# A change to a kernel

A Trainium2 kernel in raw Bass for eight cores. Each change is traced through the code before it is run; then its result is given, and at the end why.

## The inputs

From the reference program:

~~~python
D_MODEL = 2048
BATCH = 1
SEQ = 256
DEPTH = 1
NSA_HEADS = 16
NSA_KV_HEADS = 4
NSA_Q_PER_KV = NSA_HEADS // NSA_KV_HEADS
NSA_HEAD_DIM = 128
CMP_BLOCK = 32
CMP_STRIDE = 16
SLC_BLOCK = 64
SLC_TOP = 16
WINDOW = 512
Q_BLOCK = 128
ROPE_THETA = 500000.0
ROPE_DIM = NSA_HEAD_DIM // 4
SSM_D_INNER = D_MODEL
SSM_HEAD_DIM = 64
SSM_HEADS = SSM_D_INNER // SSM_HEAD_DIM
SSM_GROUPS = 4
SSM_HEADS_PER_GROUP = SSM_HEADS // SSM_GROUPS
SSM_STATE = 128
SSM_CONV = 4
SSM_CHUNK = 128
SSM_CONV_CH = SSM_D_INNER + 2 * SSM_GROUPS * SSM_STATE
PEER_HEADS = 8
PEER_N_KEYS = 128
PEER_N_EXPERTS = PEER_N_KEYS * PEER_N_KEYS
PEER_D_KEY = 256
PEER_TOPK = 16
TOKEN_BLOCK = 128
Q_COLS = NSA_HEADS * NSA_HEAD_DIM
KV_COLS = 3 * 2 * NSA_KV_HEADS * NSA_HEAD_DIM
NSA_GATE_COLS = 3 * NSA_HEADS
Z_COLS = SSM_D_INNER
XBC_COLS = SSM_CONV_CH
DT_COLS = SSM_HEADS
MERGE_COLS = 2 * D_MODEL
IN_SIZES = (Q_COLS, KV_COLS, NSA_GATE_COLS, Z_COLS, XBC_COLS, DT_COLS, MERGE_COLS)
EPS = 1e-6
~~~

The reference program's inputs, by name, type and shape, before any split over the cores:

~~~text
x: float32 [1, 256, 2048]
attn_norm: float32 [1, 2048]
w_in: float32 [1, 2048, 14416]
gate_bias: float32 [1, 2, 2048]
nsa_cmp_pos: float32 [1, 2, 32, 128]
nsa_cmp_w1: float32 [1, 2, 4096, 128]
nsa_cmp_b1: float32 [1, 2, 128]
nsa_cmp_w2: float32 [1, 2, 128, 128]
ssm_conv_w: float32 [1, 4, 3072]
ssm_conv_b: float32 [1, 3072]
ssm_dt_bias: float32 [1, 32]
ssm_a_log: float32 [1, 32]
ssm_d: float32 [1, 32]
ssm_norm: float32 [1, 2048]
w_branch_nsa: float32 [1, 2048, 2048]
w_branch_ssm: float32 [1, 2048, 2048]
w_out: float32 [1, 2048, 2048]
ffn_norm: float32 [1, 2048]
peer_w_q: float32 [1, 2048, 2048]
peer_sub_keys: float32 [1, 8, 2, 128, 128]
peer_u: float32 [1, 16384, 2048]
peer_v: float32 [1, 16384, 2048]
final_norm: float32 [2048]
~~~

## The kernel

This version passes the check below. Parts that the changes do not touch are left out, as marked.

~~~python
from contextlib import ExitStack
import numpy as np
import concourse.bass as bass
from concourse import mybir
from concourse.alu_op_type import AluOpType as ALU
ACT = mybir.ActivationFunctionType
AX = mybir.AxisListType
F32 = mybir.dt.float32
F32R = mybir.dt.float32r
U32 = mybir.dt.uint32
I32 = mybir.dt.int32
I16 = mybir.dt.int16
# ... lines 13 to 15 left out
D = 2048
KT = D // P
S = 256
ST = S // P
OWN = S // CORES
OWN_AT = S - OWN
J = P // OWN
COLS = D // J
EPS = 1e-6
NEG = -1e30
FLOOR = -3.0e38
HEADS, GROUPS, HD = 16, 4, 128
R = HEADS // GROUPS
SCALE = HD ** -0.5
CB, CS = 32, 16
NC = S // CS - CB // CS + 1
GN = GROUPS * NC
ROPE = HD // 4
THETA = 500000.0
SH, SHG, SPD = 32, 8, 64
CONV = 4
X_T, B_T = 16, 4
PH, NKEY, TOPK = 8, 128, 16
PASSES = PH // J
EXPERTS = PASSES * TOPK
PIECE = 2048
# ... lines 42 to 47 stand in the diff
EQUALS = 4
PICKS = 16
PARTS = 3
AFTER_X = 10
C_IDENT, C_ONES, C_TRI, C_SAME, C_IOTA = 0, P, 2 * P, 3 * P, 4 * P
C_END = C_IOTA + 16
T_MASK, T_CB, T_C01, T_TRI, T_QCOS, T_QSIN = 0, S, S + NC, S + 2 * NC, S + 2 * NC + ST * OWN, \
    S + 2 * NC + ST * OWN + ROPE // 2
T_END = T_QSIN + ROPE // 2
V_AN, V_CW, V_CBI, V_B1, V_POS, V_DTB, V_AL, V_D, V_W2 = 0, 16, 112, 136, 138, 202, 234, 266, 298
V_END = V_W2 + 2 * P
GIVEN = (V_END + T_END + 15) // 16 * 16
O_SN, O_FFN, O_FIN = range(3)
def stream_order():
    of = lambda kind, n=KT: [(kind, i) for i in range(n)]
    def spread_over(heavy, light):
        out, taken = [], 0
        for n, piece in enumerate(heavy):
            upto = (n + 1) * len(light) // len(heavy)
            out += [piece] + light[taken:upto]
# ... lines 68 to 86 left out
def core_tables(core):
# ... lines 88 to 97 left out
    for st in range(ST):
# ... lines 99 to 103 left out
    key_table = np.concatenate([np.tile(np.cos(ang), (2, 1)), np.concatenate([-np.sin(ang), np.sin(ang)])], axis=1)
# ... lines 105 to 108 left out
class Steps:
    def __init__(self, eng, sem):
        self.eng, self.sem, self.n = eng, sem, 0
    def mark(self, ins):
        self.n += 1
        ins.then_inc(self.sem, 1)
    def wait(self):
        self.eng.wait_ge(self.sem, self.n)
    def __call__(self, ins):
        self.mark(ins)
# ... lines 119 to 122 left out
def build(nc, a):
    with ExitStack() as ctx:
        def sb(name, n, dt=F32, stack=ctx):
            return stack.enter_context(nc.sbuf_tensor(name + "_sb", [P, n], dt))
        def sem(name):
            return ctx.enter_context(nc.semaphore(name))
        with ExitStack() as as_rounded:
            ring_lo = sb("ring_lo", SLOTS * PIECE, F32R, as_rounded)
            h_hi = sb("h_hi", KT * S, F32R, as_rounded)
            w_hi = sb("w_hi", 2 * PIECE, F32R, as_rounded)
            h_lo = sb("h_lo", KT * S, F32R, as_rounded)
        ring = sb("ring", SLOTS * PIECE)
        late = sb("late", KT * S)
        equal = [sb(f"equal{n}", 2 * PIECE, BF16) for n in range(EQUALS)]
        h_end = sb("h_end", KT * 64)
        tok = sb("tok", ST * D)
        kT = sb("kT", KT * S)
        mT = sb("mT", ST * SH * OWN)
        vtok = sb("vtok", ST * 2 * 512)
        bT = kT[:, 0:B_T * S]
        conv_buf = sb("conv_buf", 2 * S)
        xs_buf = sb("xs_buf", 2 * S)
        c_T = sb("c_T", GROUPS * OWN)
        q_row, z_row, g0_row, g1_row, sq_row = (sb(n, COLS) for n in ("q_row", "z_row", "g0_row", "g1_row", "sq_row"))
        c_pre = q_row[:, 0:S]
        qT = sb("qT", 512)
        oT = qT
        late_rows = late[:, 0:4 * COLS]
        x2_row, h2_row, fT = (late[:, n * COLS:(n + 1) * COLS] for n in (4, 5, 6))
        kc, vc = sb("kc", GN), sb("vc", GROUPS * HD)
        dtT = conv_buf[:, 0:S]
        hid_row, hid = xs_buf[:, 0:P], xs_buf[:, P:P + 2 * GN]
        const, given = sb("const", C_END), sb("given", GIVEN)
        par, table = given[:, 0:V_END], given[:, V_END:V_END + T_END]
        dt_s = sb("dt_s", 64 * 9)
        key_table, blocks = sb("key_table", 2 * S), sb("blocks", P)
        stat = sb("stat", 160)
        own_x = sb("own_x", COLS)
        pick = g0_row
        id_f, id_low, weight = sb("id_f", EXPERTS), sb("id_low", EXPERTS), sb("weight", EXPERTS)
        rest, count = sb("rest", 2 * EXPERTS), sb("count", EXPERTS)
        v_rows = sb("v_rows", EXPERTS, I32)
        parts = sb("parts", PARTS * EXPERTS, BF16)
# ... lines 166 to 172 stand in the diff
        iota16 = const[:, C_IOTA:C_IOTA + 16]
        own_eye = ident[:, P - OWN:P]
        own_tri = table[:, T_TRI:T_TRI + ST * OWN]
        def own_par(k):
            return late_rows[:, k * COLS:(k + 1) * COLS]
        def slot_ap(n, width=PIECE):
            at = (n % SLOTS) * PIECE
            return ring[:, at:at + width]
        bias_rows = {"mg0": g0_row[0:J, :], "mg1": g1_row[0:J, :]}
        norm_rows = late[0:J, 4 * COLS:7 * COLS]
        own_sums = tok[:, 0:SH * OWN]
        placed = [tok[:, 2048:2048 + CB * GN], vtok[:, 0:CB * GN]]
        probs = [tok[:, b * 512:(b + 1) * 512] for b in range(2)]
        probs_T = [tok[:, 1024 + b * 512:1024 + (b + 1) * 512] for b in range(2)]
        cmp_probs, cmp_probs_T = tok[:, 2048:2048 + GN], tok[:, 2112:2112 + GROUPS * P]
        def sq_pair(c):
            return kT[:, c * 1024:c * 1024 + 512]
        def rot_tmp(n):
            return tok[0:ROPE, (n % 2) * 512:(n % 2 + 1) * 512]
        h_rep = kT[:, 0:D]
        top = kT[:, D:2 * D]
        sub_keys = vtok
        ids_diag = [tok[:, s * 2048:(s + 1) * 2048] for s in range(PASSES)]
        ids_all = mT[:, 0:EXPERTS * P // 2].bitcast(I16)
        unread = top.bitcast(BF16)
        landed = [sem(f"landed{k}") for k in range(SLOTS)]
        gathered = [sem(f"gathered{k}") for k in range(SLOTS)]
# ... lines 200 to 202 left out
        v_step, a_step = sem("v_step"), sem("a_step")
        x_in = [sem(f"x_in{c}") for c in range(4)]
        E = {}
        def ev(name):
            if name not in E:
                E[name] = sem(name)
            return E[name]
# ... lines 210 to 212 left out
        def lo_ap(n):
            at = (n % SLOTS) * PIECE
            return ring_lo[:, at:at + PIECE]
        def hi_of(m):
            return w_hi[:, (m % 2) * PIECE:(m % 2 + 1) * PIECE]
# ... lines 218 to 223 left out
        gathers = [("u", e) for e in range(LEAD)]
        for e in range(EXPERTS):
            gathers.append(("v", e))
            if e + LEAD < EXPERTS:
                gathers.append(("u", e + LEAD))
        def pick_ap(e):
            return pick[:, (e % PICKS) * OWN:(e % PICKS + 1) * OWN]
        def share_ap(e):
            return shares[:, (e % 4) * PARTS * OWN:(e % 4 + 1) * PARTS * OWN]
        def sum_ap(e):
            return bank[2 + e // 5][:, (e % 5) * PARTS * OWN:(e % 5 + 1) * PARTS * OWN]
        def gather_no(kind, e):
            return N_STREAM + gathers.index((kind, e))
        def gather_round(n):
            return (n - N_STREAM) // SLOTS + 1
        @block.sync
        def _(sp):
            for c in range(4):
                sp.dma_start(tok[:, c * 1024:(c + 1) * 1024], a["x_T"][c]).then_inc(x_in[c], 16)
            for n, (kind, i) in enumerate(STREAM):
                if n >= SLOTS:
                    sp.wait_ge(piece_used, n - SLOTS + 1)
# ... lines 246 to 253 stand in the diff
                pe.wait_ge(landed[n % SLOTS], 16 * (n // SLOTS + 1))
            def wait_bank_read(o):
                if 2 <= o < FIRST_OUT["b"] + 2:
                    pe.wait_ge(tile_kept, o - 1)
                elif o >= 2:
                    pe.wait_ge(ev("conv"), o - 1 - FIRST_OUT["b"])
            def feature_tile(n, kind, i):
                o, m = out_of(kind, i), HEAVY.index((kind, i))
                hi, lo = hi_of(m), lo_ap(n)
                wait_bank_read(o)
                pe.wait_ge(hi_ready, m + 1)
                for part, (w, x) in enumerate(((hi, h_hi), (hi, h_lo), (lo, h_hi))):
                    if m == 0 and part == 1:
                        pe.wait_ge(ev("h_lo"), 4)
                    if part == 2:
                        pe.wait_ge(lo_ready, m + 1)
                    for k in range(KT):
                        if m == 0 and part == 0 and k % 4 == 0:
                            pe.wait_ge(ev("h_hi"), k // 4 + 1)
# ... lines 273 to 297 left out
            def own_piece(n, kind, i, lhs, per=1):
                b, w, cols = own_bank(kind), slot_ap(n), COLS // per
# ... lines 300 to 328 left out
            def c_piece(n, i):
                b, w = own_bank("c"), slot_ap(n)
# ... lines 331 to 340 left out
            def small_piece(n):
                w = slot_ap(n)
# ... lines 343 to 354 left out
            def w1_piece(n, m):
                w = slot_ap(n)
# ... lines 357 to 464 left out
            def ssm_out():
# ... lines 466 to 468 left out
                for h in range(SHG):
                    for st in range(ST):
                        for g in range(GROUPS):
                            head = g * SHG + h
                            mm = pe.matmul(bank[7][g * OWN:(g + 1) * OWN, h * SPD:(h + 1) * SPD],
                                           mT[:, st * SH * OWN + head * OWN:st * SH * OWN + (head + 1) * OWN],
                                           tok[:, st * D + head * SPD:st * D + (head + 1) * SPD],
# ... lines 476 to 564 left out
            turn_rows(h2_row, bank[4], ev("yn_turned"))
# ... lines 566 to 575 left out
            join_rows(stat[:, 0:1], bank[6], ev("x2_sum"))
            pe.wait_ge(ev("h2_ready"), 1)
            turn_rows(h2_row, bank[4], ev("h2_turned"))
# ... lines 579 to 588 left out
            for s, kind in enumerate(("wqa", "wqb")):
                for i in range(8):
# ... lines 591 to 593 left out
                    if (kind, i) == ("wqa", 3):
                        for j in range(J):
                            rows = slice(j * OWN, (j + 1) * OWN)
                            pe.matmul(bank[(0, 1, 6, 7)[j]][:, :], same[rows, :], h2_row[rows, :], start=True, stop=True)\
# ... lines 598 to 605 left out
                for c in range(2):
                    for j in range(J):
                        at = ((s * J + j) * 2 + c) * NKEY
                        mm = pe.matmul(bank[5][j * OWN:(j + 1) * OWN, c * NKEY:(c + 1) * NKEY],
                                       qT[:, c * P + j * OWN:c * P + (j + 1) * OWN], sub_keys[:, at:at + NKEY],
                                       start=True, stop=True)
                mm.then_inc(ev("key_scores"), 1)
            pe.wait_ge(ev("h_rep_kept"), J)
            for j in range(J):
                for h in range(2):
                    pe.matmul(bank[h][j * OWN:(j + 1) * OWN, 0:S], ident[:, j * OWN:(j + 1) * OWN],
                              x2_row[:, h * S:(h + 1) * S], start=True, stop=False)
            def push(e):
                pe.wait_ge(ev("equal_made"), e - PLAIN + 1)
                pe.wait_ge(ev("shares_made"), e - PLAIN + 1)
                if e >= PLAIN + 4:
                    pe.wait_ge(ev("picked"), e - 3)
                for later in range(e, SHARED):
                    mm = pe.matmul(sum_ap(later), equal[e % EQUALS][:, (later - e) * P:(later - e + 1) * P], share_ap(e),
                                   start=(e == PLAIN and later % 5 == 0), stop=True, skip_group_check=True)
                mm.then_inc(ev("pushed"), 1)
            def add_rows(e):
                n = gather_no("v", e)
                pe.wait_ge(gathered[n % SLOTS], 16 * gather_round(n))
# ... lines 630 to 635 stand in the diff
                mm.then_inc(ev("v_used"), 1)
            add_rows(0)
            spread_ids(1)
            add_rows(1)
            add_rows(2)
            push(PLAIN)
            add_rows(3)
            push(PLAIN + 1)
            add_rows(4)
            push(PLAIN + 2)
            for e in range(PLAIN, EXPERTS - 1):
                if e + 3 < SHARED:
                    push(e + 3)
# ... lines 649 to 655 stand in the diff
                    mm = pe.matmul(bank[q // 2][j * OWN:(j + 1) * OWN, (q % 2) * P:(q % 2 + 1) * P],
                                   pick_ap(e), slot_ap(gather_no("v", e))[:, at:at + P],
                                   start=False, stop=(q % 2 == 1))
                mm.then_inc(ev("quarter_done"), 1)
            def join_half(h):
                pe.wait_ge(ev("x3_sq"), h + 1)
                mm = pe.matmul(bank[6][:, 0:1], same, stat[:, 80 + h:81 + h], start=(h == 0), stop=(h == 1))
                if h == 1:
                    mm.then_inc(ev("x3_sum"), 1)
            pe.wait_ge(ev("picked"), EXPERTS)
            for q in range(QUARTERS):
                last_quarter(q)
            join_half(0)
            join_half(1)
        @block.gpsimd
        def _(pool):
            pool.memset(ones, 1.0).then_inc(ev("shapes_made"), 1)
            pool.wait_ge(ev("shapes_made"), 1)
            pool.affine_select(ident, ones, pattern=[[-1, P]], compare_op=ALU.is_equal, fill=0.0, base=0,
                               channel_multiplier=1).then_inc(ev("shapes_made"), 1)
# ... lines 676 to 679 left out
            pool.wait_ge(ev("sq_ready"), 4)
            pool.dma_start(blocks[0:J, :], a["blocks"]).then_inc(ev("bias_in"), 16)
            for n, kind in enumerate(bias_rows):
                pool.dma_start(bias_rows[kind], a["row_par"][:, n * COLS:(n + 1) * COLS]).then_inc(ev("bias_in"), 16)
            for c in range(4):
                pool.wait_ge(ev("h_ready"), c + 1)
                pool.tensor_copy(h_end[:, c * 256:(c + 1) * 256].rearrange("p (k t) -> p k t", k=4),
                                 tok[:, c * 1024:(c + 1) * 1024].rearrange("p (k t) -> p k t", k=4)[:, :, S - 64:S])\
                    .then_inc(ev("h_end"), 1)
            wait_used(pool, "x", X_T - 1)
            pool.dma_start(norm_rows, a["row_par"][:, 2 * COLS:]).then_inc(ev("norms_in"), 16)
            pool.wait_ge(ev("m_ready"), ST)
            pool.dma_start(sub_keys[:, :], a["sub_keys"]).then_inc(ev("sub_keys_in"), 16)
            for m, (kind, e) in enumerate(gathers):
                n = N_STREAM + m
                if kind == "u" and e % TOPK == 0:
                    pool.wait_ge(ev("expert_ready"), e // TOPK + 1)
                if m < SLOTS:
                    pool.wait_ge(piece_used, n - SLOTS + 1)
# ... lines 699 to 714 stand in the diff
                                            bass.IndirectOffsetOnAxis(ap=v_rows[:, e:e + 1], axis=0),
                                            bounds_check=NKEY * NKEY - 1, oob_is_err=False)\
                        .then_inc(gathered[n % SLOTS], 16)
                else:
                    pool.indirect_dma_start(slot_ap(n), None, a["peer_" + kind],
                                            bass.IndirectOffsetOnAxis(ap=expert[:, e:e + 1], axis=0))\
                        .then_inc(gathered[n % SLOTS], 16)
        @block.scalar
        def _(act):
            st = Steps(act, a_step)
            act.dma_start(given[:, :], a["given"]).then_inc(ev("given_in"), 16)
            def copy(out, x):
                return act.activation(out, x, ACT.Copy)
            def root(src, count):
                act.wait_ge(ev(src), count)
                act.activation(stat[:, 2:3], stat[:, 1:2], ACT.Sqrt).then_inc(ev(src + "_root"), 1)
            for c in range(4):
                act.wait_ge(x_in[c], 16)
                act.activation(kT[:, c * 1024:(c + 1) * 1024], tok[:, c * 1024:(c + 1) * 1024], ACT.Square)\
# ... lines 734 to 736 left out
            act.activation(mT[:, S:2 * S], mT[:, 0:S], ACT.Sqrt).then_inc(ev("x_root"), 1)
            def split_hi(m):
                n = AT[HEAVY[m]]
                act.wait_ge(landed[n % SLOTS], 16 * (n // SLOTS + 1))
                if m >= 2:
                    wait_used(act, *HEAVY[m - 2])
                copy(hi_of(m), slot_ap(n)).then_inc(hi_ready, 1)
# ... lines 744 to 778 left out
            def exp_scores(g):
                act.wait_ge(ev("scored"), g + 1)
                for b in range(2):
                    part = probs[g % 2][:, b * S:(b + 1) * S]
                    act.activation(part, part, ACT.Exp, bias=stat[:, 16 + g * 2 + b:17 + g * 2 + b],
                                   accum_out=stat[:, 32 + g * 2 + b:33 + g * 2 + b]).then_inc(ev("exps"), 1)
# ... lines 785 to 796 left out
            for n, (kind, i) in enumerate(STREAM[:AT["bs", 0]]):
# ... lines 798 to 820 left out
                if (kind, i) == ("slck", 1):
                    act.wait_ge(ev("dt_in"), 1)
                    act.activation(dt_s[:, 192:256], dt_s[:, 128:192], ACT.Exp, scale=-1.0).then_inc(ev("dt_exp"), 1)
# ... lines 824 to 834 left out
                elif (kind, i) == ("wink", 2):
                    act.wait_ge(ev("hid_turned"), 1)
                    for c in range(2):
                        act.activation(hid[:, c * GN:(c + 1) * GN], bank[6][:, c * 64:c * 64 + GN], ACT.Gelu,
                                       bias=par[:, V_B1 + c:V_B1 + c + 1]).then_inc(ev("hid_ready"), 1)
# ... lines 840 to 846 left out
                elif (kind, i) == ("v", 7):
                    act.wait_ge(ev("cmp_scored"), 1)
                    for g in range(GROUPS):
                        part = cmp_probs[:, g * NC:(g + 1) * NC]
                        act.activation(part, part, ACT.Exp, bias=stat[:, 48 + g:49 + g],
                                       accum_out=stat[:, 56 + g:57 + g]).then_inc(ev("cmp_exps"), 1)
# ... lines 853 to 882 left out
            root("y_var", 1)
# ... lines 884 to 888 left out
            root("x2_var", 1)
# ... lines 890 to 900 left out
            for s, kind in enumerate(("wqa", "wqb")):
# ... lines 902 to 907 left out
                if s == 0:
                    act.wait_ge(ev("choice_in"), 1)
                    act.activation(choice_gate[:, 0:TOPK], choice_gate[:, 0:TOPK], ACT.Exp).then_inc(ev("choice_exp"), 1)
                    keep_ids(0)
            def act_of(e):
                act.wait_ge(ev("u_used"), e + 1)
                act.activation(act_row[:, e:e + 1], dot[:, e:e + 1], ACT.Gelu).then_inc(ev("acted"), 1)
            def weight_parts(e):
# ... lines 916 to 918 left out
                act.wait_ge(ev("gates_kept"), e // TOPK + 1)
                st(act.activation(left[0], act_row[:, e:e + 1], ACT.Copy, scale=choice_gate[:, e:e + 1]))
                for n in range(PARTS - 1):
                    st(copy(part(n), left[n]))
                    st(act.activation(left[n + 1], part(n), ACT.Identity, bias=left[n], scale=-1.0))
                copy(part(PARTS - 1), left[PARTS - 1]).then_inc(ev("parts_ready"), 1)
            def count_equal(e):
                act.wait_ge(ev("equal_made"), e - PLAIN + 1)
                n = (SHARED - e) * P
                act.activation(unread[:, 0:n], equal[e % EQUALS][:, 0:n], ACT.Copy, accum_out=count[:, e:e + 1])\
                   .then_inc(ev("counted"), 1)
            def weigh(e):
                act_of(e)
                if PLAIN <= e < SHARED:
                    weight_parts(e)
            for e in range(4):
                weigh(e)
            act.wait_ge(ev("choice_in"), 2)
            act.activation(choice_gate[:, TOPK:2 * TOPK], choice_gate[:, TOPK:2 * TOPK], ACT.Exp)\
               .then_inc(ev("choice_exp"), 1)
            keep_ids(1)
            for e in range(4, PLAIN + 2):
                weigh(e)
# ... lines 942 to 953 stand in the diff
            def inverse_root(var, root, tmp, out):
                st(v.reciprocal(out, root))
                st(v.tensor_tensor(tmp, out, out, ALU.mult))
                st(v.tensor_tensor(tmp, tmp, var, ALU.mult))
                st(v.tensor_scalar(tmp, tmp, -0.5, 1.5, ALU.mult, ALU.add))
                st(v.tensor_tensor(out, out, tmp, ALU.mult))
            def row_rstd(total, n, name):
                v.tensor_scalar(stat[:, 1:2], total, 1.0 / n, EPS, ALU.mult, ALU.add).then_inc(ev(name), 1)
                v.wait_ge(ev(name), 1)
                v.wait_ge(ev(name + "_root"), 1)
                inverse_root(stat[:, 1:2], stat[:, 2:3], stat[:, 3:4], stat[:, 4:5])
            v.memset(hid_row[:, :], 0.0).then_inc(ev("hid_cleared"), 1)
            v.wait_ge(ev("shapes_made"), 2)
            st(v.tensor_reduce(same[:, 0:OWN], ident.rearrange("p (j t) -> p t j", j=J), AX.X, ALU.add))
            v.tensor_copy(same[:, OWN:P].rearrange("p (j t) -> p j t", j=J - 1),
                          same[:, 0:OWN].unsqueeze(1).broadcast_to([P, J - 1, OWN])).then_inc(ev("same_made"), 1)
            for c in range(4):
                v.wait_ge(ev("sq_ready"), c + 1)
                v.tensor_tensor(sq_pair(c), sq_pair(c), kT[:, c * 1024 + 512:(c + 1) * 1024], ALU.add)\
# ... lines 973 to 975 left out
                for k in range(4 * c, 4 * c + 4):
                    st.mark(v.tensor_scalar(tok[:, k * S:(k + 1) * S], tok[:, k * S:(k + 1) * S],
# ... lines 978 to 980 left out
            v.tensor_scalar(mT[:, 0:S], bank[7][:, 0:S], 1.0 / D, EPS, ALU.mult, ALU.add).then_inc(ev("x_var"), 1)
# ... lines 982 to 989 left out
            def split_lo(m):
                n = AT[HEAVY[m]]
                v.wait_ge(hi_ready, m + 1)
                v.tensor_tensor(lo_ap(n), slot_ap(n), hi_of(m).bitcast(F32), ALU.subtract).then_inc(lo_ready, 1)
# ... lines 994 to 1004 left out
            def dt_bias():
                v.wait_ge(ev("dt_turned"), 1)
                st(v.tensor_tensor(by_tile(dt), by_tile(bank[4][:, 0:64]),
                                   par[:, V_DTB:V_DTB + SH].unsqueeze(1).broadcast_to([P, ST, SH]), ALU.add))
                st(v.tensor_scalar(s_, dt, -1.0, None, ALU.mult))
                v.tensor_tensor(mag, dt, s_, ALU.max).then_inc(ev("dt_in"), 1)
            def softplus():
                v.wait_ge(ev("dt_exp"), 2)
                st(v.tensor_scalar(s_, u, 2.0, None, ALU.add))
# ... lines 1014 to 1016 left out
                st(v.tensor_scalar(acc, s2, 1.0 / 17, 1.0 / 15, ALU.mult, ALU.add))
                for k in (13, 11, 9, 7, 5, 3, 1):
                    st(v.tensor_tensor(acc, acc, s2, ALU.mult))
                    st(v.tensor_scalar(acc, acc, 1.0 / k, None, ALU.add))
                st.mark(v.tensor_tensor(acc, acc, s_, ALU.mult))
                st.mark(v.tensor_scalar(dt, dt, 0.0, None, ALU.max))
                st(v.tensor_scalar(neg_a, neg_a, -1.0, None, ALU.mult))
                st(v.scalar_tensor_tensor(dt, acc, 2.0, dt, ALU.mult, ALU.add))
# ... lines 1025 to 1037 left out
            def segments():
                v.wait_ge(ev("own_acs"), 1)
                for t in range(ST):
                    for half in range(2):
                        h0 = half * SH // 2
                        at = t * SH * OWN + half * 512
                        st.mark(v.tensor_tensor(
# ... lines 1045 to 1055 left out
            def rope_k(n):
# ... lines 1057 to 1071 left out
                st.mark(v.tensor_tensor(two(other), two(other), over(key_table[0:ROPE, S:2 * S]), ALU.mult))
                st(v.tensor_tensor(two(k), two(k), over(key_table[0:ROPE, 0:S]), ALU.mult))
                v.tensor_tensor(k, k, other, ALU.add).then_inc(ev("k_roped"), 1)
            def place(c):
# ... lines 1076 to 1082 left out
                for r in range(CB // CS):
                    pos = par[:, V_POS + c * CB + r * CS:V_POS + c * CB + (r + 1) * CS]
                    for g in range(GROUPS):
                        ins = v.tensor_tensor(out[:, r * CS:(r + 1) * CS, g, :], chunks[:, :, g, r:r + NC],
                                              pos.unsqueeze(2).broadcast_to([P, CS, NC]), ALU.add)
                ins.then_inc(ev("placed"), 1)
            def rope_q():
# ... lines 1090 to 1094 left out
                tmp = sq_row[:, 0:4 * R * half].rearrange("p (n r d) -> p n r d", n=4, r=R)
                cos, sin = (table[:, c:c + half].unsqueeze(1).broadcast_to([P, R, half]) for c in (T_QCOS, T_QSIN))
                for n, (x, f) in enumerate(((x1, cos), (x2, sin), (x2, cos), (x1, sin))):
                    st.mark(v.tensor_tensor(tmp[:, n], x, f, ALU.mult))
                st.wait()
                st.mark(v.tensor_tensor(x1, tmp[:, 0], tmp[:, 1], ALU.subtract))
                v.tensor_tensor(x2, tmp[:, 2], tmp[:, 3], ALU.add).then_inc(ev("q_roped"), 1)
# ... lines 1102 to 1106 left out
            def cmp_score():
                v.wait_ge(ev("cmp_scores"), 1)
                c3 = cmp_probs.rearrange("p (g n) -> p g n", g=GROUPS)
                st(v.scalar_tensor_tensor(c3, bank[7][:, 0:GN].rearrange("p (g n) -> p g n", g=GROUPS), SCALE,
                                          table[:, T_CB:T_CB + NC].unsqueeze(1).broadcast_to([P, GROUPS, NC]),
                                          ALU.mult, ALU.add))
                v.tensor_reduce(stat[:, 48:52], c3, AX.X, ALU.max, negate=True).then_inc(ev("cmp_scored"), 1)
            def cmp_prob():
# ... lines 1115 to 1117 left out
                st(v.reciprocal(stat[:, 64:68], stat[:, 56:60]))
                st(v.tensor_tensor(stat[:, 64:68], stat[:, 64:68],
                                   gate[:, 0:12].rearrange("p (g b) -> p b g", b=3)[:, 0], ALU.mult))
                st(v.tensor_tensor(c3, c3, table[:, T_C01:T_C01 + NC].unsqueeze(1).broadcast_to([P, GROUPS, NC]), ALU.mult))
                v.tensor_tensor(c3, c3, stat[:, 64:68].unsqueeze(2).broadcast_to([P, GROUPS, NC]), ALU.mult)\
                 .then_inc(ev("cmp_probs"), 1)
            def score(g):
# ... lines 1125 to 1128 left out
                st(v.scalar_tensor_tensor(p3, bank[4 + g % 2][:, :].rearrange("p (b s) -> p b s", b=2), SCALE,
                                          table[:, T_MASK:T_MASK + S].unsqueeze(1).broadcast_to([P, 2, S]),
                                          ALU.mult, ALU.add))
                v.tensor_reduce(stat[:, 16 + 2 * g:18 + 2 * g], p3, AX.X, ALU.max, negate=True).then_inc(ev("scored"), 1)
            def prob(g):
                v.wait_ge(ev("exps"), 2 * g + 2)
                w = stat[:, 72 + 2 * g:74 + 2 * g]
                st(v.reciprocal(w, stat[:, 32 + 2 * g:34 + 2 * g]))
# ... lines 1137 to 1139 left out
            def conv(tile, n, o):
# ... lines 1141 to 1147 left out
                st(v.tensor_scalar(out, u[:, 0:S], w(CONV - 1), par[:, V_CBI + tile:V_CBI + tile + 1], ALU.mult, ALU.add))
                for back in range(1, CONV):
                    ins = v.scalar_tensor_tensor(out[:, back:S], u[:, 0:S - back], w(CONV - 1 - back), out[:, back:S],
                                                 ALU.mult, ALU.add)
# ... lines 1152 to 1154 left out
            def conv_c():
                v.wait_ge(ev("c_turned"), 1)
                for g in range(GROUPS):
# ... lines 1158 to 1160 left out
                    st(v.tensor_scalar(out, bank[4][:, at:at + OWN], w(CONV - 1), par[:, V_CBI + tile:V_CBI + tile + 1],
                                       ALU.mult, ALU.add))
                    for back in range(1, CONV):
                        st(v.scalar_tensor_tensor(out, bank[4][:, at - back:at - back + OWN], w(CONV - 1 - back), out,
                                                  ALU.mult, ALU.add))
                v.nop().then_inc(ev("c_conv"), 1)
                v.nop().then_inc(ev("c_conv_in"), 1)
            def mixing():
# ... lines 1169 to 1176 left out
                st.mark(v.tensor_tensor(heads(skip, 0), own_eye.unsqueeze(1).broadcast_to([P, SH, OWN]),
                                        par[:, V_D:V_D + SH].unsqueeze(2).broadcast_to([P, SH, OWN]), ALU.mult))
                for t in range(ST):
                    m = mT[:, t * SH * OWN:(t + 1) * SH * OWN].rearrange("p (g h t) -> p g h t", g=GROUPS, h=SHG)
                    ins = v.tensor_tensor(m, m, cb[:, t * P:(t + 1) * P].rearrange("p (g t) -> p g t", g=GROUPS)
# ... lines 1182 to 1186 left out
                last = mT[:, (ST - 1) * SH * OWN:ST * SH * OWN]
                v.tensor_tensor(last, last, skip, ALU.add).then_inc(ev("m_ready"), 1)
# ... lines 1189 to 1246 left out
            st(v.tensor_tensor_reduce(out=sq_row[:, :], in0=z_row[:, :], in1=z_row[:, :], scale=1.0, scalar=0.0,
                                      op0=ALU.mult, op1=ALU.add, accum_out=stat[:, 0:1]))
            row_rstd(stat[:, 0:1], COLS, "y_var")
            v.wait_ge(ev("norm_kept"), 3)
            v.scalar_tensor_tensor(h2_row, z_row[:, :], stat[:, 4:5], own_par(O_SN), ALU.mult, ALU.mult)\
# ... lines 1252 to 1256 left out
            v.tensor_tensor(g1_row[:, :], g1_row[:, :], g0_row[:, :], ALU.add).then_inc(ev("merged"), 1)
            wait_product(v, "wo")
            v.wait_ge(ev("own_x_kept"), 1)
            v.tensor_tensor(x2_row, own_bank("wo")[:, :], own_x[:, :], ALU.add).then_inc(ev("x2_ready"), 1)
            v.wait_ge(ev("x2_ready"), 1)
            v.tensor_tensor_reduce(out=sq_row[:, :], in0=x2_row, in1=x2_row, scale=1.0, scalar=0.0,
                                   op0=ALU.mult, op1=ALU.add, accum_out=stat[:, 0:1]).then_inc(ev("x2_sq"), 1)
            v.wait_ge(ev("x2_sum"), 1)
            row_rstd(bank[6][:, 0:1], D, "x2_var")
            v.scalar_tensor_tensor(h2_row, x2_row, stat[:, 4:5], own_par(O_FFN), ALU.mult, ALU.mult)\
# ... lines 1267 to 1272 left out
            paf, pbf = top[:, 1696:1712], top[:, 1712:1728]
            key0, key1, total = top[:, 1728:1744], top[:, 1744:1760], top[:, 1760:1761]
            mat = lambda x: x.rearrange("p (k a) -> p k a", k=TOPK)
            rows = lambda x: x.unsqueeze(2).broadcast_to([P, TOPK, TOPK])
            cols = lambda x: x.unsqueeze(1).broadcast_to([P, TOPK, TOPK])
            def best_keys(s):
# ... lines 1279 to 1284 left out
                for x, y, val, at in halves:
                    st.mark(v.max(val[:, 0:8], x))
                st.wait()
                v.nop(nofuse=True)
                for x, y, val, at in halves:
                    st.mark(v.max_index(at[:, 0:8], val[:, 0:8], x))
                    st.mark(v.match_replace(y, val[:, 0:8], x, FLOOR))
                st.wait()
                v.nop(nofuse=True)
                for x, y, val, at in halves:
                    st.mark(v.max(val[:, 8:16], y))
                st.wait()
                v.nop(nofuse=True)
                for x, y, val, at in halves:
                    st.mark(v.max_index(at[:, 8:16], val[:, 8:16], y))
                st.wait()
                v.nop(nofuse=True)
            def best_pairs():
                st.apart(v.tensor_tensor(mat(cand), rows(sv[:, 0:16]), cols(sv[:, 16:32]), ALU.add))
                st.mark(v.tensor_copy(sif, si))
                st.apart(v.max(best[:, 0:8], cand))
                st.mark(v.max_index(pos[:, 0:8], best[:, 0:8], cand))
                st.apart(v.match_replace(cand2, best[:, 0:8], cand, FLOOR))
                st.apart(v.max(best[:, 8:16], cand2))
                st(v.max_index(pos[:, 8:16], best[:, 8:16], cand2))
                st.mark(v.tensor_scalar(pa, pos, 4, None, ALU.logical_shift_right))
                st(v.tensor_scalar(pb, pos, 15, None, ALU.bitwise_and))
                st.mark(v.tensor_copy(paf, pa))
                st(v.tensor_copy(pbf, pb))
            def experts_of(s):
                both = ((paf, eq, key0), (pbf, eq2, key1))
                for place_, e, _ in both:
                    st.mark(v.tensor_tensor(mat(e), rows(place_), cols(iota16), ALU.is_equal))
                st.wait()
                for c, (_, e, _) in enumerate(both):
                    st.mark(v.tensor_tensor(mat(e), mat(e), cols(sif[:, c * 16:(c + 1) * 16]), ALU.mult))
                st.wait()
                for _, e, key in both:
                    st.mark(v.tensor_reduce(key, mat(e), AX.X, ALU.add))
                st.wait()
                v.scalar_tensor_tensor(expert[:, s * TOPK:(s + 1) * TOPK], key0, float(NKEY), key1, ALU.mult, ALU.add)\
                 .then_inc(ev("expert_ready"), 1)
                st(v.scalar_tensor_tensor(id_f[:, s * TOPK:(s + 1) * TOPK], key0, float(NKEY), key1, ALU.mult, ALU.add))
# ... lines 1328 to 1333 stand in the diff
                g = choice_gate[:, s * TOPK:(s + 1) * TOPK]
                v.tensor_scalar(g, best, best[:, 0:1], None, ALU.subtract).then_inc(ev("choice_in"), 1)
                v.wait_ge(ev("choice_exp"), s + 1)
                st(v.tensor_reduce(total, g, AX.X, ALU.add))
                st(v.reciprocal(total, total))
                v.tensor_scalar(g, g, total, None, ALU.mult).then_inc(ev("gates_kept"), 1)
                v.wait_ge(ev("gates_kept"), s + 1)
            def diag_of_ids(s):
                ids = id_f[:, s * TOPK:(s + 1) * TOPK]
                st.mark(v.tensor_scalar(id_low[:, s * TOPK:(s + 1) * TOPK], ids, float(NKEY * NKEY), None, ALU.subtract))
                v.tensor_tensor(ids_diag[s].rearrange("p (k q) -> p k q", k=TOPK),
                                ident.unsqueeze(1).broadcast_to([P, TOPK, P]), ids.unsqueeze(2).broadcast_to([P, TOPK, P]),
                                ALU.mult).then_inc(ev("ids_diag"), 1)
            def compare(e):
                if e == PLAIN:
                    v.wait_ge(ev("ids_kept"), 4 * PASSES)
                if e >= PLAIN + EQUALS:
                    v.wait_ge(ev("pushed"), e - PLAIN - EQUALS + 1)
                    v.wait_ge(ev("counted"), e - PLAIN - EQUALS + 1)
                n = (SHARED - e) * P
# ... lines 1354 to 1356 left out
            def row_or_none(e):
                v.wait_ge(ev("counted"), e - PLAIN + 1)
                v.scalar_tensor_tensor(v_rows[:, e:e + 1], count[:, e:e + 1], float(NKEY * NKEY), id_low[:, e:e + 1],
                                       ALU.mult, ALU.add).then_inc(ev("v_rows_ready"), 1)
# ... lines 1361 to 1368 left out
            def pick_sum(e):
                v.wait_ge(ev("pushed"), min(e + 4, SHARED) - PLAIN)
                v.wait_ge(ev("counted"), e - PLAIN + 1)
                if e >= PICKS:
                    v.wait_ge(ev("v_used"), e - PICKS + 1)
                st(v.tensor_reduce(pick_ap(e), sum_ap(e).rearrange("p (n t) -> p t n", n=PARTS), AX.X, ALU.add))
                v.scalar_tensor_tensor(pick_ap(e), count[:, e:e + 1].broadcast_to([P, OWN]), 1.0, pick_ap(e),
                                       ALU.is_equal, ALU.mult).then_inc(ev("picked"), 1)
            def choose(s):
                best_keys(s)
                best_pairs()
                experts_of(s)
            def u_dot(e):
                n = gather_no("u", e)
                v.wait_ge(gathered[n % SLOTS], 16 * gather_round(n))
                v.tensor_tensor_reduce(out=slot_ap(n), in0=slot_ap(n), in1=h_rep, scale=1.0, scalar=0.0,
                                       op0=ALU.mult, op1=ALU.add, accum_out=dot[:, e:e + 1]).then_inc(ev("u_used"), 1)
            def pick_own(e):
                v.wait_ge(ev("acted"), e + 1)
                if e >= PICKS:
                    v.wait_ge(ev("v_used"), e - PICKS + 1)
# ... lines 1390 to 1395 stand in the diff
            u_dot(0)
            u_dot(1)
            pick_own(0)
            best_keys(1)
            u_dot(2)
            pick_own(1)
            best_pairs()
            u_dot(3)
            pick_own(2)
            experts_of(1)
            diag_of_ids(1)
            u_dot(4)
            pick_own(3)
            u_dot(5)
            pick_own(4)
            u_dot(6)
            for e in range(PLAIN, SHARED):
                compare(e)
                u_dot(e + 2)
                share_out(e)
                row_or_none(e)
                if e >= PLAIN + 4:
                    pick_sum(e - 4)
            for e in range(SHARED - 4, SHARED):
                pick_sum(e)
            for e in range(SHARED, EXPERTS):
                pick_own(e)
            for h in range(2):
                v.wait_ge(ev("x3_sq"), h + 1)
# ... lines 1425 to 1438 stand in the diff
    return w.reshape(KT // per, per, P, -1).transpose(0, 2, 1, 3).reshape(KT // per, P, -1)
def columns(x):
    return x.reshape(-1, P).T
def spread(x):
    return np.broadcast_to(x, (P, x.shape[-1]))
def lay_out(x, attn_norm, w_in, gate_bias, nsa_cmp_pos, nsa_cmp_w1, nsa_cmp_b1, nsa_cmp_w2, ssm_conv_w, ssm_conv_b,
            ssm_dt_bias, ssm_a_log, ssm_d, ssm_norm, w_branch_nsa, w_branch_ssm, w_out, ffn_norm, peer_w_q,
            peer_sub_keys, peer_u, peer_v, final_norm):
    at = np.cumsum([0, HEADS * HD, 6 * GROUPS * HD, 3 * HEADS, D, (X_T + 2 * B_T) * P, SH, 2 * D])
    q, kv, gates, z, xbc, dt, merge = (w_in[0][:, at[n]:at[n + 1]] for n in range(7))
    branch = lambda b, c: kv[:, (b * 2 + c) * GROUPS * HD:(b * 2 + c + 1) * GROUPS * HD]
    gates = gates.reshape(D, GROUPS, R, 3).transpose(0, 2, 1, 3).reshape(D, 3 * HEADS)
    cw = ssm_conv_w[0].reshape(CONV, X_T + 2 * B_T, P)
    par = np.concatenate([
        columns(attn_norm[0]), cw.transpose(2, 1, 0).reshape(P, -1), columns(ssm_conv_b[0]), nsa_cmp_b1[0].T,
        nsa_cmp_pos[0].transpose(2, 0, 1).reshape(P, 2 * CB), spread(ssm_dt_bias[0]), spread(ssm_a_log[0]),
        spread(ssm_d[0]), nsa_cmp_w2[0].transpose(1, 0, 2).reshape(P, 2 * P)], axis=1)
    assert par.shape[1] == V_END
    shared = {
        "small": row_tiles(np.concatenate([dt, gates], axis=1), KT),
# ... lines 1459 to 1461 left out
        "w1": nsa_cmp_w1[0].reshape(2, 4, 8, P, P).transpose(1, 3, 2, 0, 4).reshape(4, P, PIECE),
        "x": feature_tiles(xbc[:, 0:X_T * P]), "b": feature_tiles(xbc[:, X_T * P:(X_T + B_T) * P]),
        "c": row_tiles(xbc[:, (X_T + B_T) * P:], 4),
        "q": row_tiles(q, 1), "z": row_tiles(z, 1), "mg0": row_tiles(merge[:, 0:D], 1), "mg1": row_tiles(merge[:, D:], 1),
        "bn": row_tiles(w_branch_nsa[0], 1), "bs": row_tiles(w_branch_ssm[0], 1), "wo": row_tiles(w_out[0], 1),
        "wqa": row_tiles(peer_w_q[0][:, 0:D // 2], 2), "wqb": row_tiles(peer_w_q[0][:, D // 2:], 2),
        "peer_u": peer_u[0],
        "peer_v": peer_v[0].reshape(-1, J, QUARTERS, P).transpose(0, 2, 1, 3).reshape(-1, D),
        "sub_keys": peer_sub_keys[0].transpose(3, 0, 1, 2).reshape(P, 2 * PH * NKEY),
        "blocks": (np.arange(J)[:, None] == np.arange(P)[None, :] // OWN).astype(np.float32),
        "row_par": np.concatenate([p.reshape(J, COLS) for p in (gate_bias[0, 0], gate_bias[0, 1], ssm_norm[0], ffn_norm[0],
                                                                final_norm)], axis=1),
# ... lines 1474 to 1476 left out
    for core in range(CORES):
        table, key_table = core_tables(core)
        seen = np.concatenate([np.zeros((OWN_AT - core * OWN, D), np.float32), x[0][:(core + 1) * OWN]])
        each.append({"x": np.ascontiguousarray(seen.T.reshape(4, KT // 4, P, S).transpose(0, 2, 1, 3).reshape(4, P, KT // 4 * S)),
                     "given": np.pad(np.concatenate([par, table], axis=1), ((0, 0), (0, GIVEN - V_END - T_END))),
# ... lines 1482 to 1484 left out
def kernel(**inputs):
# ... lines 1486 to 1491 left out
    a.update({n: d[n] for n in ("given", "peer_u", "peer_v", "sub_keys", "row_par", "key_table", "blocks")})
# ... lines 1493 to 1496 left out
    out = [r.results[c]["out"].reshape(J, OWN, COLS).transpose(1, 0, 2).reshape(OWN, D) for c in range(CORES)]
    return np.ascontiguousarray(np.concatenate(out))[None]
~~~

## The check

Each version is built for the chip and then run in the instruction-level simulator with its race detector on. The run must end, and the outputs must be finite and agree with the reference within bounds. A version can fail by a data race, a semaphore race, a deadlock, NaN or inf, wrong values, a read of memory that it has not written, or a refusal by the build. The simulator fills memory that was never written with NaN and refuses most reads of bytes that still belong to an earlier tile.

## Change 1, to the kernel above

~~~diff
--- before.py
+++ after.py
@@ -42,6 +42,7 @@
 SLOTS = 9
 SMALL = SH + 3 * HEADS
 QUARTERS, QUARTER = 4, 512
+HALF = PIECE // 2
 SHARED = EXPERTS - 2
 PLAIN = 5
 LEAD = 8
@@ -166,7 +167,7 @@
         shares = sb("shares", 4 * PARTS * OWN, BF16)
         tri_short = sb("tri_short", P, BF16)
         gate = sb("gate", 64)
-        expert, last_rows = sb("expert", EXPERTS, I32), sb("last_rows", QUARTERS, I32)
+        expert, last_rows = sb("expert", EXPERTS, I32), sb("last_rows", QUARTERS + 2, I32)
         dot, act_row, choice_gate = sb("dot", EXPERTS), sb("act_row", EXPERTS), sb("choice_gate", EXPERTS)
         bank = [ctx.enter_context(nc.psum_tensor(f"bank{i}", [P, 512], F32)) for i in range(8)]
         ident, ones, tri, same = (const[:, c:c + P] for c in (C_IDENT, C_ONES, C_TRI, C_SAME))
@@ -246,8 +247,8 @@
                 width = KT * SMALL if kind == "small" else PIECE
                 sp.dma_start(slot_ap(n, width), a[kind][i]).then_inc(landed[n % SLOTS], 16)
             sp.wait_ge(ev("out_ready"), 1)
-            sp.dma_start(a["out"], h2_row).then_inc(ev("stored"), 16)
-            sp.wait_ge(ev("stored"), 16)
+            sp.dma_start(a["out"][:, 0:S], h2_row[:, 0:S]).then_inc(ev("stored"), 16)
+            sp.wait_ge(ev("stored"), 32)
         @block.tensor
         def _(pe):
             def use_piece(n):
@@ -630,6 +631,8 @@
                 pe.wait_ge(ev("picked"), e + 1)
                 by_block = slot_ap(n).rearrange("p (h q j c) -> p h j q c", h=2, q=2, j=J)
                 for h in range(2):
+                    if (e, h) == (EXPERTS - 2, 1):
+                        pe.wait_ge(gathered[(n + 1) % SLOTS], 16 * gather_round(n + 1))
                     for j in range(J):
                         mm = pe.matmul(bank[h][j * OWN:(j + 1) * OWN, 0:S].rearrange("p (q c) -> p q c", q=2),
                                        pick_ap(e), by_block[:, h, j], start=False, stop=False)
@@ -649,7 +652,7 @@
                 add_rows(e)
             def last_quarter(q):
                 e = EXPERTS - 1
-                n = gather_no("v", e) + q
+                n = gather_no("v", e) + 1 + q
                 pe.wait_ge(gathered[n % SLOTS], 16 * gather_round(n))
                 for j in range(J):
                     at = q * QUARTER + j * P
@@ -699,16 +702,25 @@
                 else:
                     last_kind, last = gathers[m - SLOTS]
                     pool.wait_ge(ev("u_used" if last_kind == "u" else "v_used"), last + 1)
-                if (kind, e) == ("v", EXPERTS - 1):
+                if (kind, e) == ("v", EXPERTS - 2):
+                    pool.wait_ge(ev("last_rows_ready"), 1)
+                    for h in range(2):
+                        if h > 0:
+                            last_kind, last = gathers[m + h - SLOTS]
+                            pool.wait_ge(ev("u_used" if last_kind == "u" else "v_used"), last + 1)
+                        pool.indirect_dma_start(slot_ap(n)[:, h * HALF:(h + 1) * HALF], None,
+                                                a["peer_v"].rearrange("e (h c) -> (e h) c", h=2),
+                                                bass.IndirectOffsetOnAxis(ap=last_rows[:, QUARTERS + h:QUARTERS + h + 1], axis=0))\
+                            .then_inc(gathered[(n + h) % SLOTS], 16)
+                elif (kind, e) == ("v", EXPERTS - 1):
                     pool.wait_ge(ev("last_rows_ready"), 1)
                     for q in range(QUARTERS):
-                        if q > 0:
-                            last_kind, last = gathers[m + q - SLOTS]
-                            pool.wait_ge(ev("u_used" if last_kind == "u" else "v_used"), last + 1)
+                        last_kind, last = gathers[m + 1 + q - SLOTS]
+                        pool.wait_ge(ev("u_used" if last_kind == "u" else "v_used"), last + 1)
                         pool.indirect_dma_start(slot_ap(n)[:, q * QUARTER:(q + 1) * QUARTER], None,
                                                 a["peer_v"].rearrange("e (q c) -> (e q) c", q=QUARTERS),
                                                 bass.IndirectOffsetOnAxis(ap=last_rows[:, q:q + 1], axis=0))\
-                            .then_inc(gathered[(n + q) % SLOTS], 16)
+                            .then_inc(gathered[(n + 1 + q) % SLOTS], 16)
                 elif kind == "v" and PLAIN <= e < SHARED:
                     pool.wait_ge(ev("v_rows_ready"), e - PLAIN + 1)
                     pool.indirect_dma_start(slot_ap(n), None, a["peer_v"],
@@ -942,12 +954,16 @@
             for e in range(PLAIN, SHARED):
                 count_equal(e)
                 weigh(e + 2)
+            act.wait_ge(ev("eps_made"), 1)
             act.activation(stat[:, 5:6], ones[:, 0:1], ACT.Sqrt)
             for h in range(2):
                 act.wait_ge(ev("quarter_done"), 2 * h + 2)
                 act.activation(sq_row[:, h * S:(h + 1) * S], bank[h][:, 0:S], ACT.Square,
                                accum_out=stat[:, 80 + h:81 + h]).then_inc(ev("x3_sq"), 1)
-            root("x3_var", 1)
+            act.wait_ge(ev("x3_sum"), 1)
+            act.activation(stat[:, 2:3], bank[6][:, 0:1], ACT.Sqrt, bias=stat[:, 6:7], scale=1.0 / D).then_inc(ev("x3_root"), 1)
+            act.wait_ge(ev("out_ready"), 2)
+            act.dma_start(a["out"][:, S:2 * S], h2_row[:, S:2 * S]).then_inc(ev("stored"), 16)
         @block.vector
         def _(v):
             st = Steps(v, v_step)
@@ -1328,6 +1344,10 @@
                 if s == PASSES - 1:
                     st(v.scalar_tensor_tensor(total, key0[:, TOPK - 1:TOPK], float(NKEY), key1[:, TOPK - 1:TOPK],
                                               ALU.mult, ALU.add))
+                    st(v.scalar_tensor_tensor(pbf[:, 0:1], key0[:, TOPK - 2:TOPK - 1], float(NKEY),
+                                              key1[:, TOPK - 2:TOPK - 1], ALU.mult, ALU.add))
+                    for h in range(2):
+                        v.tensor_scalar(last_rows[:, QUARTERS + h:QUARTERS + h + 1], pbf[:, 0:1], 2.0, float(h), ALU.mult, ALU.add)
                     for q in range(QUARTERS):
                         ins = v.tensor_scalar(last_rows[:, q:q + 1], total, float(QUARTERS), float(q), ALU.mult, ALU.add)
                     ins.then_inc(ev("last_rows_ready"), 1)
@@ -1390,6 +1410,7 @@
                 v.tensor_scalar(pick_ap(e), same[:, 0:OWN], act_row[:, e:e + 1],
                                 choice_gate[:, e:e + 1], ALU.mult, ALU.mult).then_inc(ev("picked"), 1)
             st.mark(v.tensor_copy(tri_short[:, :], tri))
+            v.memset(stat[:, 6:7], EPS).then_inc(ev("eps_made"), 1)
             choose(0)
             diag_of_ids(0)
             v.wait_ge(ev("h_rep_kept"), J)
@@ -1425,14 +1446,15 @@
                 st.mark(v.tensor_tensor(x2_row[:, h * S:(h + 1) * S], bank[h][:, 0:S], own_par(O_FIN)[:, h * S:(h + 1) * S],
                                         ALU.mult))
             v.wait_ge(ev("x3_sum"), 1)
-            v.tensor_scalar(stat[:, 1:2], bank[6][:, 0:1], 1.0 / D, EPS, ALU.mult, ALU.add).then_inc(ev("x3_var"), 1)
-            v.wait_ge(ev("x3_var"), 1)
-            v.wait_ge(ev("x3_var_root"), 1)
+            st(v.tensor_scalar(stat[:, 1:2], bank[6][:, 0:1], 1.0 / D, EPS, ALU.mult, ALU.add))
+            v.wait_ge(ev("x3_root"), 1)
             var, y, tmp = stat[:, 1:2], stat[:, 4:5], stat[:, 3:4]
             st(v.reciprocal(y, stat[:, 2:3]))
             st(v.scalar_tensor_tensor(tmp, y, var, y, ALU.mult, ALU.mult))
             st(v.tensor_scalar(tmp, tmp, -0.5, 1.5, ALU.mult, ALU.add))
-            v.tensor_scalar(h2_row, x2_row, y, tmp, ALU.mult, ALU.mult).then_inc(ev("out_ready"), 1)
+            for h in range(2):
+                v.tensor_scalar(h2_row[:, h * S:(h + 1) * S], x2_row[:, h * S:(h + 1) * S], y, tmp, ALU.mult, ALU.mult)\
+                 .then_inc(ev("out_ready"), 1)
 def feature_tiles(w):
     return w.reshape(KT, P, -1, P).transpose(2, 1, 0, 3).reshape(-1, P, KT * P)
 def row_tiles(w, per):
~~~

### Trace

1. Hunks in order.
- Constants: `HALF` = 2048 // 2 = 1024. `last_rows` grows from 4 to 6 I32 columns.
- sync: the store of `a["out"]` shrinks to columns 0:256, and the `stored` wait becomes 32.
- PE: `add_rows` gets an extra `gathered` wait for (30, 1). `last_quarter` shifts its semaphore by one.
- Pool: expert 30 is gathered in two halves on two semaphores. The semaphores for expert 31 shift by one.
- ACT: it waits `eps_made`, takes Sqrt straight from `bank[6][:, 0:1]` with bias `stat[:, 6:7]`, increments `x3_root`, then stores output columns 256:512.
- DVE, indices: `pbf[:, 0:1]` is reused and `last_rows` columns 4 and 5 are written.
- DVE, constant: a memset fills `stat[:, 6:7]`.
- DVE, tail: `x3_var` goes away, and the final scaling is split in two halves with two `out_ready` increments.

2. Sizes. OWN = 32, J = 4, COLS = 512, PASSES = 2, EXPERTS = 32, SHARED = 30. The gather order gives v_e at 8 + 2e up to v24 = 56. After that come v25 = 57, v30 = 62 and v31 = 63. u_e for e ≥ 8 sits at 2e − 7, so u30 = 53 and u31 = 55.

3. Do the semaphore values for expert 30 agree? m = 62 is relative slot 8, round 62 // 9 + 1 = 7, so PE waits 112. Earlier users 8, 17, ..., 53 give six increments of 16, and half 0 is the seventh. Half 1 increments relative slot 0. Its earlier users 0, 9, ..., 54 give 112, and half 1 makes 128. `gather_round(n + 1)` is 63 // 9 + 1 = 8, so PE waits 128. The counts match.

4. Can half 1's increment meet an older wait? Pool first waits on `gathers[62 + 1 - 9]` = gathers[54] = v23, that is `v_used` ≥ 24. That increment comes after PE's wait on 112, so no older wait on that semaphore remains open. The data go to slot 62, whose previous holder is u30, and the outer wait is `u_used` ≥ 31. Both halves are covered.

5. Expert 31. The outer wait on gathers[54] guards the data slot. q = 0..3 use relative semaphores 1..4, with waits on gathers[55..58] = u31, v24, v25, v26, so `u_used` ≥ 32 and `v_used` ≥ 25, 26, 27. PE waits `n = gather_no("v", e) + 1 + q`, indices 64..67, all round 8, value 128. Each of these semaphores had seven earlier users, so 128 takes exactly the new increment.

6. Could the longer wait `v_used` ≥ 27 close a cycle? `add_rows(26)` needs gather 60 (v28) for nothing; it needs v26 = 58, already issued on Pool before 62, and `picked` ≥ 27. `pick_sum(26)` needs pushes through 29, which depend on compares and not on v31. `u_dot(31)` runs in the loop trip e = 29 on gather 55. `last_rows_ready` comes from `experts_of(1)`, well before that loop. There is no cycle.

7. Row numbers. Expert 30 is k = 14 of pass 1, and `key0[:, TOPK - 2:TOPK - 1]` is column 14. The index is 2·id + h, at most 32767, against `"e (h c) -> (e h) c"` with 32768 rows of 1024. `by_block[:, h, j]` reads columns 1024h onward, since "h q j c" is 2·2·4·128. The halves line up.

8. Is `pbf` still live? Its last reader is the `is_equal` against `cols(iota16)`, followed by `st.wait()`. The new write goes through `st(...)`, so both `last_rows` writes read a finished value. `pbf` is at `top` column 1712. `unread` takes at most 3200 bf16 = 1600 fp32 words, so it stays below. The two new writes carry no increment of their own, but four later instructions on the same queue precede `last_rows_ready`. The Trainium skill's PSUM page calls the VectorE queue strict FIFO, and column 3's increment follows them.

9. `stat[:, 6:7]`: the memset increments `eps_made` and ACT waits for it before the first Sqrt, so the bias is written before it is read. No printed line uses column 6 for anything else.

10. Output. DVE increments `out_ready` after half 0 and again after half 1. sync waits 1 and reads columns 0:256, ACT waits 2 and reads 256:512. `stored` reaches 32 only when both DMAs have finished, and sync waits 32. Neither store reads a half still being written.

11. Bank 6 at the tail. PE's `join_half(1)` increments `x3_sum`. ACT now runs `act.wait_ge(ev("x3_sum"), 1)` and then reads `bank[6][:, 0:1]`. DVE runs `v.wait_ge(ev("x3_sum"), 1)` and then `st(v.tensor_scalar(stat[:, 1:2], bank[6][:, 0:1], ...))`. Does anything order the two reads? DVE's next cross-engine wait is `x3_root`, which stands after its bank read. ACT waits for nothing from DVE between `x3_sum` and its own read. With the removed `x3_var` pair, ACT then read `stat[:, 1:2]` instead of the bank. So the two reads are unordered and are released by the same increment.

12. Do two reads matter? The Trainium skill's page on PSUM says any two different engines on one bank and quadrant at once raise `PSUM_COLLISION`, ScalarE read with VectorE read included, and colliding readers mostly get wrong data. Both reads here cover 128 partitions, so all four quadrants coincide.

13. Does the printed code keep this rule elsewhere? For `bank[h]`, ACT's Square waits `quarter_done` while DVE waits `x3_sq`, which ACT's read increments, although both only read. For sums, `pick_sum(5)` waits pushes 5..8, and `push(9)`, into another column range of bank 3, waits `picked` ≥ 6. Accesses to one bank are kept apart there; step 11 has no such wait.

14. Correction to step 6: the mention of v28 is beside the point; v26 = 58 is what matters, and the conclusion holds.

15. Weighing. The gather rewrite, row numbers, aliases and split store hold up. The remaining fault is the ACT and DVE read of bank 6 after one `x3_sum`, with no order in either direction. The arithmetic would be right if both reads returned good data. The forecast is an unordered access pair on a PSUM bank; the doubt is whether the detector counts a pair of reads.

Verdict before the run: it fails with a data race (chance of passing: 27 in 100).

### Result

The version failed with a data race.

~~~text
PsumBankConflict: PSUM bank conflict (core 0): Activation READ(bank6) and the earlier DVE READ(bank6) both use PSUM bank 6, partitions 0-31, and nothing orders them: the earlier instruction is DVE instruction #621 and engine Activation is only synchronized with DVE instructions through #618.
Prior Instruction I-6906 : DVE TensorScalarPtr wait:S[x3_sum]>=1 out=[dt.float32@stat_sb_set+1:[[160, 128], [1, 1]]] in=[dt.float32@bank6_set:[[512, 128], [1, 1]], 0.00048828125, 0.000001] op0=AluOpType.mult reverse0=False op1=AluOpType.add reverse1=False apply_transpose=False is_tensor_scalar_addr=False is_scalar_tensor_tensor=False is_tensor_tensor_scan=False negate_second_output=False  update:S[v_step]++1
Current Instruction I-5648 : ACT Activation wait:S[x3_sum]>=1 out=[dt.float32@stat_sb_set+2:[[160, 128], [1, 1]]] in=[dt.float32@bank6_set:[[512, 128], [1, 1]], dt.float32@stat_sb_set+6:[[160, 128], [1, 1]], 0.00048828125, 0] func=ActivationFunctionType.Sqrt  update:S[x3_root]++1
~~~

## Trying a fix

Step 11 found this fault: DVE #621 `TensorScalarPtr` and the ACT `Sqrt` both read bank6 after `x3_sum` >= 1, and ACT is synchronized with DVE only through #618. The `x3_root` wait must precede DVE's bank read, which keeps the direct Sqrt and needs no new semaphore.

~~~diff
--- before.py
+++ after.py
@@ -1447,6 +1447,6 @@
                                         ALU.mult))
             v.wait_ge(ev("x3_sum"), 1)
+            v.wait_ge(ev("x3_root"), 1)
             st(v.tensor_scalar(stat[:, 1:2], bank[6][:, 0:1], 1.0 / D, EPS, ALU.mult, ALU.add))
-            v.wait_ge(ev("x3_root"), 1)
             var, y, tmp = stat[:, 1:2], stat[:, 4:5], stat[:, 3:4]
             st(v.reciprocal(y, stat[:, 2:3]))
~~~

ACT's Sqrt increments `x3_root` on completion, so DVE's read of bank 6 now follows ACT's read. ACT needs only `x3_sum` and the early `eps_made` before that Sqrt, so the moved wait closes no cycle, and no count changes. The remaining risk is a fault that the first one hid, in the split stores on `stored` or in left-out lines that use `stat` column 6. The printed lines show neither, so a pass is likely. Chance of passing: 91 in 100.

The patched version passed the check.

The patch cures the fault. The run confirms that DVE's wait on `x3_root` orders the two reads of bank 6; the patched version was not run on a chip. It gives up only the possible overlap of ACT's Sqrt with DVE's variance, and every part of change 1 stays. The forecast's "ACT needs only `x3_sum` and the early `eps_made`" is too narrow: ACT's queue also waits `quarter_done` for 2 and 4 first.

## Why change 1 failed

The deciding rule stands in the Trainium skill's page on PSUM: two engines must not use one bank and quadrant at once, reads against reads included. Before the change DVE alone read the bank there, while ACT waited `x3_var` and read `stat[:, 1:2]`.

A chip could be harmed, since that page has colliding readers mostly getting wrong data. Whether these two short reads would overlap on a chip was not tested.

The trace in hindsight. The forecast was right. Step 11 decided it, with step 12 supplying the rule.

Step 6's mention of gather 60 (v28) plays no part, as step 14 says; `add_rows(26)` needs v26 at gather 58. Step 9's "before the first Sqrt" is wrong: ACT runs Sqrt earlier, for instance for `x_root`. The wait precedes the tail's first Sqrt, so the step's conclusion holds.

The recounts agree: values 112 and 128 for expert 30, 128 for expert 31's four parts, 3200 bf16 as 1600 words.

Step 8's claim that `st(...)` yields a finished value rests on left-out lines of `Steps`.

The result settles step 15's doubt: the detector does count a pair of reads. The patched version keeps the gather changes and the split store and passed, so the check found no cycle there and no second fault behind the first.

To carry over. When a change lets a second engine read a PSUM result directly, list every other engine's access to that bank and quadrant and find the wait that orders each pair, two reads included. Two readers' waits for the same increment do not by themselves order either reader after the other.
